# A change to a kernel

A Trainium2 kernel in raw Bass. Each change is traced through the code before it is run; then its result is given, and at the end why.

## The inputs

From the reference program:

~~~python
D_MODEL = 1024
BATCH = 1
SEQ = 512
DEPTH = 1
DEC_BATCH = 1
DEC_SEQ = 256
PAST_LEN = 128
MIX_W = D_MODEL
ATT_W = MIX_W // 2
ATT_HEADS = 4
ATT_V_DIM = ATT_W // ATT_HEADS
ATT_QK_DIM = ATT_V_DIM // 2
ROT_DIM = ATT_QK_DIM // 4
ROPE_THETA = 500000.0
Q_BLOCK = 128
M_W = MIX_W - ATT_W
M_HEADS = 4
M_HEAD_DIM = M_W // M_HEADS
M_CHUNK = 128
CONV_K = 5
N_GATES = 4 * M_HEADS
SPLITS = (ATT_W, ATT_W, ATT_W, M_W, M_W, M_W, M_W, N_GATES)
PROJ_W = sum(SPLITS)
SPLIT_AT = tuple(sum(SPLITS[:j + 1]) for j in range(len(SPLITS) - 1))
PEER_HEADS = 8
PEER_QDIM = 256
PEER_HALF = PEER_QDIM // 2
N_KEYS = 128
N_EXPERTS = N_KEYS * N_KEYS
PEER_TOPK = 16
PEER_BLOCK = 128
PLE_DIM = 256
EPS = 1e-6
kernel_name = "hymba_diffattn_mlstm_peer_encoder"
_drawn_inputs = setup_inputs
def setup_inputs(seed: int = 0) -> dict:
    key = jax.random.key(seed)
    ks = jax.random.split(key, 24)
    f32 = jnp.float32
    nrm = lambda k, shape, scale: jax.random.normal(k, shape, f32) * scale
    gain = lambda k, shape: 1.0 + 0.02 * jax.random.normal(k, shape, f32)
    f_bias = jnp.linspace(3.0, 6.0, M_HEADS, dtype=f32)
    zb = jnp.zeros((M_HEADS,), f32)
    gate_off = jnp.stack([zb, f_bias, zb, f_bias])
    gate_bias = (0.1 * jax.random.normal(ks[6], (DEPTH, 4, M_HEADS), f32) + gate_off).reshape(DEPTH, N_GATES)
    return {
        "x_prompt": nrm(ks[0], (BATCH, SEQ, D_MODEL), 1.0),
        "x_sample": nrm(ks[1], (DEC_BATCH, DEC_SEQ, D_MODEL), 1.0),
        "p_prompt": nrm(ks[2], (DEPTH, BATCH, SEQ, PLE_DIM), 1.0),
        "p_sample": nrm(ks[3], (DEPTH, DEC_BATCH, DEC_SEQ, PLE_DIM), 1.0),
        "norm_mix": gain(ks[4], (DEPTH, D_MODEL)),
        "w_in": nrm(ks[5], (DEPTH, D_MODEL, PROJ_W), D_MODEL ** -0.5),
        "gate_bias": gate_bias,
        "conv_qk": nrm(ks[7], (DEPTH, CONV_K, 2 * M_W), CONV_K ** -0.5),
        "lambda_qk": nrm(ks[8], (DEPTH, 4, ATT_QK_DIM), 0.1),
        "attn_gain": gain(ks[9], (DEPTH, ATT_V_DIM)),
        "mlstm_gain": gain(ks[10], (DEPTH, M_W)),
        "w_out": nrm(ks[11], (DEPTH, MIX_W, D_MODEL), MIX_W ** -0.5),
        "norm_ffn": gain(ks[12], (DEPTH, D_MODEL)),
        "peer_wq": nrm(ks[13], (DEPTH, D_MODEL, PEER_HEADS * PEER_QDIM), D_MODEL ** -0.5),
        "peer_subkeys": nrm(ks[14], (DEPTH, PEER_HEADS, 2, N_KEYS, PEER_HALF), PEER_HALF ** -0.5),
        "peer_u": nrm(ks[15], (DEPTH, N_EXPERTS, D_MODEL), D_MODEL ** -0.5),
        "peer_v": nrm(ks[16], (DEPTH, N_EXPERTS, D_MODEL), PEER_HEADS ** -0.5),
        "norm_ple": gain(ks[17], (DEPTH, D_MODEL)),
        "ple_w_gate": nrm(ks[18], (DEPTH, D_MODEL, D_MODEL), D_MODEL ** -0.5),
        "ple_w_proj": nrm(ks[19], (DEPTH, PLE_DIM, D_MODEL), PLE_DIM ** -0.5),
        "norm_final": gain(ks[20], (D_MODEL,)),
    }
def setup_inputs(seed=0):
    import zlib
    import numpy as np
    out = dict(_drawn_inputs(seed))
    spreads = {}
    factors = {'attn_gain': 9.719,
     'mlstm_gain': 8.529,
     'norm_ffn': 9.068,
     'norm_ple': 64.0,
     'norm_final': 8.674}
    for name, (base, spread) in spreads.items():
        noise = np.random.default_rng([zlib.crc32(name.encode()), seed]).standard_normal(out[name].shape)
        drawn = base * np.exp(spread * noise) if base else spread * noise
        out[name] = __import__('jax').numpy.asarray(drawn.astype(out[name].dtype))
    for name, factor in factors.items():
        out[name] = (out[name] * factor).astype(out[name].dtype)
    return out
~~~

## The kernel

This version passes the check below. Parts that the changes do not touch are left out, as marked.

~~~python
from contextlib import ExitStack
import concourse.bass as bass
from concourse import mybir
ALU = mybir.AluOpType
ACT = mybir.ActivationFunctionType
AX = mybir.AxisListType
F32 = mybir.dt.float32
U32 = mybir.dt.uint32
BF16 = mybir.dt.bfloat16
P = 128
D = 1024
DC = D // P
NT = 6
TOK = NT * P
SEQS = [(0, 4), (4, 2)]
H = 4
# ... lines 17 to 19 left out
PH = 8
K16 = 16
NSLOT = PH * K16
EPS = 1e-6
LAM_INIT = 0.2
NEG = -3.0e38
NK = 128
TU = 8
ND = NT - 1
# ... lines 29 to 43 stand in the diff
GATE0 = 3584
NIN = len(BLOCKS)
def hymba_layer(nc, x_a, x_b, pT_a, pT_b, norm_mix, w_in, gate_w, gate_b, conv_w, lambda_qk, attn_gain,
                mlstm_gain, w_out, norm_ffn, peer_wq, subkeysT, uT, peer_u, peer_v, norm_ple,
                ple_w_gate, ple_w_proj, norm_final, rope, y_a, y_b):
    ctx = ExitStack()
    with ctx:
        def sb(name, shape, dt=F32):
            return ctx.enter_context(nc.sbuf_tensor(name, shape, dt))
        def sem(name):
            return ctx.enter_context(nc.semaphore(name))
        WORDS = 48640
        arena = sb("arena", [P, WORDS])
        def view(at, *dims):
            n = 1
            for d in dims:
                n *= d
            assert at + n <= WORDS, (at, dims)
            v = arena[:, at:at + n]
            if len(dims) == 2:
                return v.rearrange("p (a b) -> p a b", a=dims[0])
            if len(dims) == 3:
                return v.rearrange("p (a b c) -> p a b c", a=dims[0], b=dims[1])
            return v
        X = view(0, NT, D)
        HT_AT = NT * D
        hT = view(HT_AT, DC, TOK)
        catT = hT
        W_AT = HT_AT + DC * TOK
        W = view(W_AT, 2, DC, 512)
        FREE = W_AT + 2 * DC * 512
# ... lines 75 to 77 left out
        at = FREE + 2 * H * (516 + 260)
        mT = view(at, 2 * H, TOK)
        att = view(at, NT, H * P)
        at += 2 * H * TOK
        vm = view(at, NT, H, P + 1)
        at += NT * H * (P + 1)
        mo = view(at, NT, H * P)
        at += NT * H * P
        av = view(at, NT, H * P)
        at += NT * H * P
        wsA = view(at, 2, 4, 512)
        wsB = view(at + 4096, 2, 2, 256)
        hn = view(at, 2, D)
        junk = view(at + 2 * D, D)
        stg = view(at + 3 * D, 2, 512)
        prob = view(at, 2, 2, 512)
        comb = view(at + 2048, 2, 512)
        combT = view(at + 3072, 2, 512)
        at += 2 * 4 * 512 + 2 * 2 * 256
        wbc = view(at, D)
        at += D
# ... lines 99 to 104 left out
        sel = view(4 * D, 2 * H, P)[0:36]
        assert at <= WORDS, at
        R1 = HT_AT
        uf = view(R1, 4, DC * NK)
        ubf = arena[:, R1 + 4 * D:R1 + 6 * D].bitcast(BF16)
# ... lines 110 to 116 stand in the diff
        xl = xbf[:, DC * DTOK:2 * DC * DTOK].rearrange("p (c n) -> p c n", c=DC)
        S_AT = X_AT + DC * TOK
        now = view(S_AT, 2 * PH * P)
        cand = view(S_AT + 2048, PH, K16 * K16)
        onehot = view(S_AT + 4096, NSLOT, K16)
        hn2 = view(S_AT, 2, D)
        junk2 = view(S_AT + 2 * D, D)
        wbc2 = view(S_AT + 3 * D, D)
        O_AT = S_AT + 6144
        oh = view(O_AT, 2 * TU, 2, NK)
        gst_a = view(O_AT + 4096, 2, DTOK)
# ... lines 128 to 133 stand in the diff
        sst = view(O_AT + 3584, 2, NT, P)
        assert X_AT + DC * DTOK + D <= S_AT
        vf = view(G_AT, 2, GRP, D)
# ... lines 137 to 143 stand in the diff
        assert O_AT + 2 * GRP * DTOK <= E_AT
        pT = view(X_AT, 2, TOK)
        wp = view(X_AT + 2 * TOK, 2, D)
        sig = view(O_AT, 2, 512)
# ... lines 148 to 165 left out
        gw = sb("gw", [P, DC, 2, 36])
# ... lines 167 to 193 left out
        def peer_tiny(*dims, dt=F32):
            n = 1
            for d in dims:
                n *= d
            v = pk[:, kp[0]:kp[0] + n]
            kp[0] += n
            assert kp[0] <= 2740
            if dt != F32:
                v = v.bitcast(dt)
            if len(dims) == 2:
                v = v.rearrange("p (a b) -> p a b", a=dims[0])
            elif len(dims) == 3:
                v = v.rearrange("p (a b c) -> p a b c", a=dims[0], b=dims[1])
            return v
        topv = peer_tiny(PH, 2, K16)
        topi = peer_tiny(PH, 2, K16, dt=U32)
        topf = peer_tiny(PH, 2, K16)
        bestv = peer_tiny(PH, K16)
        bestc = peer_tiny(PH, K16, dt=U32)
        rank_u = peer_tiny(NSLOT, dt=U32)
        rank = peer_tiny(NSLOT)
        e1 = peer_tiny(NSLOT)
        e2 = peer_tiny(NSLOT)
        gate = peer_tiny(NSLOT)
        eT = peer_tiny(3, P)
        iota_f = peer_tiny(NK)
        idx = peer_tiny(NSLOT, dt=U32)
        idx_now = peer_tiny(RING, dt=U32)
# ... lines 222 to 228 stand in the diff
        x_ready = [sem(f"x_ready{t}") for t in range(NT)]
        w_ready = [sem(f"w_ready{i}") for i in range(2)]
        lam_ready = sem("lam_ready")
        consts_ready = sem("consts_ready")
# ... lines 233 to 260 left out
        u_ready = [sem(f"u_ready{i}") for i in range(4)]
        uh_done, u_split = sem("uh_done"), sem("u_split")
        up_done = sem("up_done")
        gelu_done = sem("gelu_done")
        ga_out = [sem("ga_out0"), sem("ga_out1")]
# ... lines 266 to 276 stand in the diff
        v_ready = [sem("v_ready0"), sem("v_ready1")]
        ga_ready = [sem("ga_ready0"), sem("ga_ready1")]
        vh_done = sem("vh_done")
        vl_done = sem("vl_done")
# ... lines 281 to 289 left out
        def x_rows(t):
            src = x_a if t < 4 else x_b
            r = (t - seq_of(t)[0]) * P
            return src[r:r + P, :]
        def row_of(w):
# ... lines 295 to 301 stand in the diff
            if not isinstance(value, int):
                eng.sem_inc(held[{nc.vector.engine: "dve", nc.gpsimd.engine: "pool", nc.scalar.engine: "act"}[eng.engine]], 1)
        w_blocks = [w_in[:, c:c + 512] for _, c in BLOCKS]
        w_blocks += [w_out[:, 512 * i:512 * i + 512] for i in range(2)]
# ... lines 306 to 317 left out
        def _(sp):
# ... lines 319 to 322 left out
            sp.dma_start(X[:, 0], x_rows(0)).then_inc(x_ready[0], 16)
            sp.dma_start(wbc, row_of(norm_mix)).then_inc(wbc_ready, 16)
            for t in range(1, NT):
                sp.dma_start(X[:, t], x_rows(t)).then_inc(x_ready[t], 16)
# ... lines 327 to 339 left out
            for t in range(NT):
                sp.dma_start(X[:, t], x_rows(t)).then_inc(x_ready[t], 16)
# ... lines 342 to 349 left out
            with sp.Fori(0, NK // 4) as i:
                for k in range(4):
                    sp.wait_ge(u_split, i * 4 + k + 1)
                    sp.dma_start(uf[:, k], uT[bass.ds(i * 4 + k, 1)].rearrange("o p n -> (o p) n")).then_inc(u_ready[k], 16)
            def load_v(g, b):
                sp.wait_ge(vl_done, g * GRP + GRP)
                sp.dma_start(vf[:, b], v_rows[:, bass.ds(g * GRP, GRP), :]).then_inc(v_ready[b], 16)
# ... lines 357 to 366 stand in the diff
            sp.wait_ge(up_done, NK + 2)
            for b in range(2):
                sp.wait_ge(ga_out[b], 16 * NK // 2 + 16)
            load_weights(1, 1)
            with sp.Fori(1, NGRP // 2) as i:
# ... lines 372 to 391 left out
        def _(pool):
# ... lines 393 to 396 left out
            g.iota(iota_f, pattern=[[1, NK]], base=0, channel_multiplier=0,
# ... lines 398 to 407 left out
            pool.sem_inc(row_used, RING)
            g.memset(sel, 0.0).then_inc(mk, 1)
            pool.wait_ge(mk, 4)
            for i in range(2 * H):
                row = 32 * (i // H) + i % H
                g.affine_select(out=sel[:, i], in_=sel[:, i], compare_op=ALU.not_equal, fill=-1.0,
                                base=-row, pattern=[[0, P]], channel_multiplier=1).then_inc(made, 1)
# ... lines 415 to 421 left out
                        sign = 1 if d == 0 else -1
                        g.affine_select(out=w, in_=w, compare_op=ALU.is_ge, fill=0.0, base=0,
                                        pattern=[[sign, P]], channel_multiplier=-sign).then_inc(w_mask, 1)
            for q in range(2 * PH):
                pool.wait_ge(ps_copied, q + 1)
                pool.dma_start(scr_s[:, :, q].rearrange("t p n -> p t n"), sst[:, q % 2]).then_inc(score_out[q % 2], 16)
# ... lines 428 to 479 stand in the diff
                for t in range(NT):
                    pe.wait_ge(N[k]["hn"], t + 1)
                    for half in range(2):
                        n = 2 * t + half
                        if n >= 2:
                            pe.wait_ge(N[k]["hT"], n - 1)
                        src = (hn if k == "mix" else hn2)[:, t % 2]
                        for c in range(4):
                            mm = nc.tensor.transpose(ps[:, half, c * P:(c + 1) * P],
                                                     src[:, (4 * half + c) * P:(4 * half + c + 1) * P], ident[:])
                        mm.then_inc(N[k]["trans"], 1)
            def contract(out, lhs, rhs, n=DC):
# ... lines 492 to 498 left out
            for kind in range(2):
                contract(ps[0:36, 2 + kind, :], lambda c: gw[:, c, kind, :], lambda c: hT[:, c, 0:512])
                contract(ps[0:36, 4 + kind, 0:256], lambda c: gw[:, c, kind, :],
# ... lines 502 to 590 left out
            def turn(m):
# ... lines 592 to 660 left out
            pe.sem_inc(up_done, 2)
            pe.sem_inc(g_mm, 2)
            def up(n, k):
                pe.wait_ge(u_split, n + 5)
                pe.wait_ge(gelu_done, n + 1)
                for c in range(DC):
                    for w, x in ((uh, xh), (uh, xl), (ul, xh)):
                        for b in range(2):
                            mm = nc.tensor.matmul(ps[:, 2 * (k % 2) + b, 0:HALF_T], w[k % 2][:, c, :],
                                                  x[:, c, b * HALF_T:(b + 1) * HALF_T],
                                                  start=(c == 0 and w is uh and x is xh),
                                                  stop=(c == DC - 1 and w is ul))
                mm.then_inc(up_done, 1)
            def gate_matrices(n, k):
                pe.wait_ge(oh_ready, n + 1)
                pe.wait_ge(g_evac, n + 1)
                for i in range(TU):
                    s = TU * (k % 2) + i
# ... lines 679 to 681 left out
            def turn_tables(t):
                pe.wait_ge(gate_ready, t + 2)
                pe.wait_ge(g_evac, t * 16 + 2)
                for i, e in enumerate((e1, e2, gate)):
                    mm = nc.tensor.transpose(ps[:, 4, i * P:(i + 1) * P], e, ident[:])
                mm.then_inc(tab_trans, 1)
            pe.wait_ge(x_split, 2)
            with pe.Fori(0, U_FIRST) as i:
                for k in range(4):
# ... lines 691 to 697 stand in the diff
                for k in range(4):
                    up(t * (4 * TILE_STEPS) + (4 * U_FIRST + UNITS + k), k)
            with pe.Fori(U_FIRST + ND * TILE_STEPS, NK // 4) as i:
                for k in range(4):
                    up(i * 4 + k, k)
            pe.wait_ge(gelu_done, NK + 2)
            pe.wait_ge(g_evac, ND * UNITS + 2)
            pe.sem_inc(dn_done, 4 * ND)
            with pe.Fori(0, NGRP // 2) as i:
                for b in range(2):
                    pe.wait_ge(vl_done, i * (2 * GRP) + (b * GRP + 3 * GRP))
                    pe.wait_ge(act_done, i * (2 * GRP) + (b * GRP + 3 * GRP))
                    for o in range(2 * ND):
                        t, half = divmod(o, 2)
                        n = i * (4 * ND) + (b * 2 * ND + o)
                        pe.wait_ge(add_done, n + (2 * ND - NBANK + 1))
                        for k in range(GRP):
                            for pa, pv in ((0, 0), (0, 1), (1, 0)):
                                mm = nc.tensor.matmul(ps[:, o % NBANK, :], abf[:, b, pa, k, t * P:(t + 1) * P],
                                                      vbf[:, b, pv, k, half * 512:half * 512 + 512],
                                                      start=(k == 0 and pa + pv == 0), stop=(k == GRP - 1 and pa == 1))
# ... lines 719 to 734 left out
        def _(act):
            a = nc.scalar
            def norm(k):
                for t in range(NT):
# ... lines 739 to 743 left out
                    a.activation(j, X[:, t], ACT.Square, accum_out=ssq[:, t:t + 1]).then_inc(N[k]["ssq"], 1)
                act.wait_ge(N[k]["var"], 1)
                a.activation(rstd, var, ACT.Sqrt).then_inc(N[k]["rstd"], 1)
            def norm_copies(k):
                for n in range(2 * NT):
                    t, half = divmod(n, 2)
                    act.wait_ge(N[k]["trans"], n + 1)
                    a.activation(hT[:, 4 * half:4 * half + 4, t * P:(t + 1) * P],
                                 ps[:, half, :].rearrange("p (c n) -> p c n", c=4), ACT.Copy).then_inc(N[k]["hT"], 1)
            norm("mix")
            norm_copies("mix")
            def qk_copy(u):
                act.wait_ge(qk_trans, u + 1)
                t, part = u % NT, u // NT
                a.activation(aT[:, H * part:H * part + H, t * P:(t + 1) * P],
                             ps[:, 6 + u % 2, :].rearrange("p (c n) -> p c n", c=4), ACT.Copy).then_inc(qk_copied, 1)
            grp = 0
            units = 0
            for name, _ in BLOCKS:
                if name in ("mq", "mk"):
                    for f in range(4):
                        for (t0, nt), dst in zip(SEQS, (preA, preB)):
                            act.wait_ge(proj_done, grp + 1)
                            c = f + (4 if name == "mk" else 0)
                            a.activation(dst[:, c, 2:2 + nt * P], ps[:, 2 + grp % 4, 0:nt * P], ACT.Copy).then_inc(proj_copied, 1)
# ... lines 769 to 777 left out
                for t in range(NT):
                    act.wait_ge(proj_done, grp + 1)
                    src = ps[:, 2 + grp % 4, :]
                    if name == "mv":
                        a.activation(vm[:, t, :, 0:P], src.rearrange("p (h e) -> p h e", h=H), ACT.Copy).then_inc(proj_copied, 1)
                    elif name == "mo":
                        a.activation(mo[:, t], src, ACT.Sigmoid).then_inc(proj_copied, 1)
                    elif name == "av":
                        a.activation(av[:, t], src, ACT.Copy).then_inc(proj_copied, 1)
                    else:
                        if units >= 2:
                            act.wait_ge(qk_trans, units - 1)
                        a.activation(stg[:, units % 2], src, ACT.Copy).then_inc(proj_copied, 1)
# ... lines 791 to 801 left out
            a.activation(acol.rearrange("p t n -> p (t n)"), ps[:, 6, 0:NT * 36], ACT.Copy).then_inc(cols_done, 1)
            a.activation(floor.rearrange("p t n -> p (t n)"), ps[:, 7, 0:NT * 36], ACT.Exp, scale=-1.0).then_inc(cols_done, 1)
            act.wait_ge(cols_done, 2)
            for h in range(H):
# ... lines 806 to 808 left out
                for j in range(NT):
                    t0, nt = seq_of(j)
                    i = j - t0
                    for d in range(2):
                        lo, hi = (i * P, nt * P) if d == 0 else (0, (i + 1) * P)
                        if nt == 4:
                            src, dst = ps[:, 2 * d, lo:hi], wsA[:, d, i, lo:hi]
                        else:
                            src, dst = ps[:, 1, 256 * d + lo:256 * d + hi], wsB[:, d, i, lo:hi]
                        r = 32 * d + h
                        a.activation(dst, src, ACT.Exp, bias=acol[:, j, r:r + 1]).then_inc(w_exp, 1)
# ... lines 820 to 831 left out
            def copy_turned(m):
# ... lines 833 to 836 left out
                a.activation(combT[:, m % 2, 0:nt * P], ps[:, 4 + m % 2, 0:nt * P], ACT.Copy).then_inc(combT_done, 1)
            def take_att(m):
                h, t = divmod(m, NT)
                act.wait_ge(att_mm, m + 1)
                a.activation(att[:, t, h * P:(h + 1) * P], ps[:, 6 + m % 2, 0:P], ACT.Copy)
# ... lines 842 to 855 left out
            for t in range(NT):
                act.wait_ge(ctrans, 2 * t + 1)
                a.activation(catT[:, 0:H, t * P:(t + 1) * P], ps[:, 0, :].rearrange("p (c n) -> p c n", c=4), ACT.Copy,
                             scale=again08).then_inc(cat_done, 1)
                act.wait_ge(ctrans, 2 * t + 2)
                for h in range(H):
                    ins = a.activation(catT[:, H + h, t * P:(t + 1) * P], ps[:, 1, h * P:(h + 1) * P], ACT.Copy,
                                       scale=mgain[:, h:h + 1])
                ins.then_inc(cat_done, 1)
# ... lines 865 to 867 left out
            for q in range(2 * PH):
                act.wait_ge(pq_done, q + 1)
                if q >= 2:
                    act.wait_ge(ps_done, q - 1)
                a.activation(qT[:, q % 2, 0:512], ps[:, 2 + 2 * (q % 2), :], ACT.Copy)
                a.activation(qT[:, q % 2, 512:TOK], ps[:, 3 + 2 * (q % 2), 0:256], ACT.Copy).then_inc(pq_copied, 1)
# ... lines 874 to 892 stand in the diff
                wait_for(act, best_ready, t + 1)
                a.activation(gate, bestv.rearrange("p a b -> p (a b)"), ACT.Exp).then_inc(gate_e, 1)
            def load_scores(t):
                wait_for(act, chosen, t)
                act.dma_start(now, scr_s[bass.ds(t, 1)].rearrange("o p q n -> (o p) (q n)")).then_inc(now_ready, 16)
            for q in range(2):
# ... lines 899 to 928 stand in the diff
                load_scores(t + 3)
                plain_gelus(t)
            tile_gelus(ND - 2, True)
            plain_gelus(ND - 2)
            tile_gelus(ND - 1, False)
            plain_gelus(ND - 1)
            def first_part_of_v(i, b):
                wait_for(act, v_ready[b], i * 16 + 16)
                for k in range(GRP):
# ... lines 938 to 947 stand in the diff
            with act.Fori(1, NGRP // 2) as i:
                for b in range(2):
                    wait_for(act, dn_done, i * (4 * ND) + (b + 1) * 2 * ND)
                    first_part_of_v(i, b)
# ... lines 952 to 962 left out
        def _(dve):
            v = nc.vector
            steps = [0]
            def link(ins):
                steps[0] += 1
                ins.then_inc(dve_step, 1)
                dve.wait_ge(dve_step, steps[0])
            def norm(k, gain, loads):
                dve.wait_ge(N[k]["ssq"], NT)
                link(v.tensor_scalar(var, ssq, 1.0 / D, EPS, ALU.mult, ALU.add))
# ... lines 973 to 975 left out
                for t in range(NT):
# ... lines 977 to 981 left out
                    v.scalar_tensor_tensor((hn if k == "mix" else hn2)[:, t % 2], X[:, t], rstd[:, t:t + 1], gain,
                                           ALU.mult, ALU.mult).then_inc(y_ready if k == "fin" else N[k]["hn"], 1)
            norm("mix", wbc, 1)
            dve.wait_ge(consts_ready, 16 * 6)
            for kind, name in enumerate(("i", "f")):
                dve.wait_ge(gates_done, kind + 1)
                v.tensor_scalar(gates[name][:, 0:512], ps[0:36, 2 + kind, :], gb[0:36, kind:kind + 1], None,
                                ALU.add).then_inc(gates_copied, 1)
                v.tensor_scalar(gates[name][:, 512:TOK], ps[0:36, 4 + kind, 0:256], gb[0:36, kind:kind + 1], None,
                                ALU.add).then_inc(gates_copied, 1)
            dve.wait_ge(gates_copied, 4)
            v.scalar_tensor_tensor(gates["e"], gates["f"], -1.0, gates["f"], ALU.mult, ALU.max).then_inc(gate_abs, 1)
            dve.wait_ge(lam_ready, 16)
            for i in range(2):
                if i:
                    dve.wait_ge(lam_sum, 1)
                v.tensor_tensor_reduce(junk_sq[:, 0:QK], lq[:, 2 * i], lq[:, 2 * i + 1], 1.0, 0.0, ALU.mult, ALU.add,
                                       lsum[:, i:i + 1]).then_inc(lam_sum, 1)
            v.tensor_scalar(again08, again, 1.0 - LAM_INIT, None, ALU.mult).then_inc(lam_done, 1)
            def convolve(c):
                dve.wait_ge(proj_copied, 2 * (c + 1))
                for k in range(5):
                    for src, dst, n in ((preA, mT[:, c, 0:512], 512), (preB, mT[:, c, 512:TOK], 256)):
                        w = convw[:, c, k:k + 1]
                        if k == 0:
                            ins = v.tensor_scalar(dst, src[:, c, 0:n], w, None, ALU.mult)
                        else:
                            ins = v.scalar_tensor_tensor(dst, src[:, c, k:k + n], w, dst, ALU.mult, ALU.add)
                    if k < 4:
                        link(ins)
                ins.then_inc(conv_done, 1)
# ... lines 1013 to 1017 left out
            def scan(dst, src, op):
                for t0, nt in SEQS:
                    cols = slice(t0 * P, (t0 + nt) * P)
                    v.tensor_tensor_scan(dst[0:32, cols], src[0:32, cols], src[0:32, cols], 0.0, op, ALU.bypass)
                    ins = v.tensor_tensor_scan(dst[32:36, cols][:, ::-1], src[32:36, cols][:, ::-1],
# ... lines 1023 to 1047 left out
            KSCALE = float(P) ** -0.5
            dve.wait_ge(cols_done, 2)
            for h in range(H):
                for j in range(NT):
# ... lines 1052 to 1056 left out
                    for d in range(2):
                        lo, hi = (i * P, nt * P) if d == 0 else (0, (i + 1) * P)
                        w = (wsA if nt == 4 else wsB)[:, d, i, lo:hi]
                        ins = v.scalar_tensor_tensor(w, ps[:, 3 + n % 2, lo:hi], KSCALE, w, ALU.mult, ALU.mult)
                    ins.then_inc(ws_ready, 1)
                for t in range(NT):
# ... lines 1063 to 1072 left out
                    ins = v.scalar_tensor_tensor(hs, num[:, 1, 0:P], rden[:, 1:2], hs, ALU.mult, ALU.add)
                    ins.then_inc(num_used, 1)
# ... lines 1075 to 1077 left out
                    v.tensor_tensor_reduce(hs, o, o, 1.0, 0.0, ALU.mult, ALU.add, mss[:, t * H + h:t * H + h + 1]).then_inc(mem_squared, 1)
            MU = NT * H
            def maxima(m):
# ... lines 1081 to 1084 left out
                v.tensor_scalar(nmax[:, m % 2], nmax[:, m % 2], QK ** -0.5, None, ALU.mult).then_inc(nm_done, 1)
            def combine(m):
# ... lines 1087 to 1097 left out
                v.scalar_tensor_tensor(comb[:, s, 0:nt * P], p1, nl, p0, ALU.mult, ALU.add).then_inc(comb_done, 1)
# ... lines 1099 to 1111 left out
            for t in range(NT):
                for arr, r in ((att, ars), (mo, mrs)):
                    x = arr[:, t].rearrange("p (h n) -> p h n", h=H)
                    v.tensor_tensor(x, x, r[:, t * H:(t + 1) * H].unsqueeze(2).to_broadcast([P, H, P]),
                                    ALU.mult).then_inc(cnorm, 1)
# ... lines 1117 to 1124 left out
            for q in range(2 * PH):
# ... lines 1126 to 1130 left out
                if q == 1:
# ... lines 1132 to 1135 left out
                    v.scalar_tensor_tensor(xn, X[:, 0], rstd[:, 0:1], wbc2, ALU.mult, ALU.mult).then_inc(xn_done, 1)
            dve.wait_ge(mk, 3)
            def choose(t):
                k = [0]
                def tlink(ins):
                    k[0] += 1
                    ins.then_inc(topk_step, 1)
                    wait_for(dve, topk_step, t * TOPK_STEPS + k[0])
                def top16(vals, inds, src):
                    tlink(v.max(vals[:, 0:8], src))
                    v.max_index(inds[:, 0:8], vals[:, 0:8], src)
                    tlink(v.match_replace(src, vals[:, 0:8], src, NEG))
                    tlink(v.max(vals[:, 8:16], src))
                    return v.max_index(inds[:, 8:16], vals[:, 8:16], src)
# ... lines 1150 to 1164 left out
                for shift, half, e in ((True, 0, e1), (False, 1, e2)):
# ... lines 1166 to 1172 left out
                    tlink(v.tensor_tensor(onehot, rank.unsqueeze(2).to_broadcast([P, NSLOT, K16]),
                                          iota16.unsqueeze(1).to_broadcast([P, NSLOT, K16]), ALU.is_equal))
                    yield
                    oh4 = onehot.rearrange("p (h j) r -> p h j r", h=PH)
                    tlink(v.tensor_tensor(oh4, oh4, topf[:, :, half].unsqueeze(2).to_broadcast([P, PH, K16, K16]), ALU.mult))
                    yield
                    tlink(v.tensor_reduce(e, onehot, AX.X, ALU.add))
                    yield
                if isinstance(t, int) and t == 0:
                    link(v.scalar_tensor_tensor(rank, e1, float(NK), e2, ALU.mult, ALU.add))
# ... lines 1183 to 1188 left out
                tlink(v.tensor_reduce(gsum, g3, AX.X, ALU.add))
                tlink(v.reciprocal(gsum, gsum))
                (v.tensor_tensor(g3, g3, gsum.unsqueeze(2).to_broadcast([P, PH, K16]), ALU.mult)).then_inc(gate_ready, 1)
                assert k[0] == TOPK_STEPS, k[0]
            def tables(t):
# ... lines 1194 to 1211 stand in the diff
                    col, s = TU * j + i, TU * (j % 2) + i
                    v.tensor_scalar(oh[:, s, 0], iota_f, eT[:, 0, col:col + 1], None, ALU.is_equal)
                    ins = v.tensor_scalar(oh[:, s, 1], iota_f, eT[:, 1, col:col + 1], eT[:, 2, col:col + 1],
                                          ALU.is_equal, ALU.mult)
                ins.then_inc(oh_ready, 1)
            def tile_gates(t, following):
                tables(t)
                steps = following
                at_exp, left = False, 4
                for j in range(P // TU):
                    build(t * 16 + j, j)
                    while steps is not None and j >= 1 and (at_exp is False or j == 13):
                        stop = next(steps, "end")
                        left -= 1
                        at_exp = at_exp or stop == "exp"
# ... lines 1227 to 1235 stand in the diff
            dve.wait_ge(gate_ready, 1)
            link(v.tensor_copy(gate0, gate))
            for _ in choose(1):
                pass
            with dve.Fori(0, ND - 1) as t:
# ... lines 1241 to 1247 stand in the diff
            def weigh(n, b, k, i):
# ... lines 1249 to 1256 stand in the diff
                v.tensor_tensor(abf[:, b, 1, k], x, abf[:, b, 0, k], ALU.subtract).then_inc(act_done, 1)
            def add_banks(n0, outs):
                for o in outs:
                    t, half = divmod(o, 2)
                    dve.wait_ge(dn_done, n0 + (o + 1 + 4 * ND))
# ... lines 1262 to 1271 stand in the diff
                for k in range(GRP):
                    if more:
                        if b == 0:
                            if k == 0:
                                wait_for(dve, dn_done, i * (4 * ND) + 4 * ND)
                            weigh(i * (2 * GRP) + (GRP + k), 1, k, i)
                        else:
# ... lines 1279 to 1285 stand in the diff
            dve.wait_ge(coef_gelu, 1)
            v.tensor_tensor(coef, coef, gate0, ALU.mult).then_inc(coef_done, 1)
            dve.wait_ge(coef_done, 1)
            dve.wait_ge(gelu_done, NK + 2)
            for b in range(2):
                dve.wait_ge(ga_out[b], 16 * NK // 2 + 16)
            with dve.Fori(0, NGRP // 2 - 1) as i:
                group(i, 0, True)
                group(i, 1, True)
# ... lines 1295 to 1301 stand in the diff
                i, t = divmod(g, NT)
                dve.wait_ge(pg_sig, g + 1)
                if g >= 2:
                    dve.wait_ge(pp_used, g - 1)
                link(v.tensor_tensor(plp[:, g % 2], ps[:, 3 + 2 * (g % 2), :], sig[:, g % 2], ALU.mult))
                x = X[:, t, 512 * i:512 * i + 512]
# ... lines 1308 to 1310 left out
def kernel(**inputs):
# ... lines 1312 to 1318 left out
    gate_w = np.zeros((D, 2, 36), w_in.dtype)
    gate_b = np.zeros((36, 2), gb.dtype)
    for d in range(2):
        for kind in range(2):
            c = 8 * d + 4 * kind
            gate_w[:, kind, 32 * d:32 * d + H] = w_in[:, GATE0 + c:GATE0 + c + H]
            gate_b[32 * d:32 * d + H, kind] = gb[c:c + H]
# ... lines 1326 to 1329 left out
    arrays = {
# ... lines 1331 to 1339 left out
        "uT": arr("peer_u")[0].reshape(NK, NK, DC, P).transpose(1, 3, 2, 0).reshape(NK, P, DC * NK),
        "peer_u": arr("peer_u")[0], "peer_v": arr("peer_v")[0], "norm_ple": arr("norm_ple")[0],
# ... lines 1342 to 1346 left out
    args = [nc.dram_tensor(k, a.shape, mybir.dt.from_np(a.dtype), kind="ExternalInput").ap() for k, a in arrays.items()]
    args += [nc.dram_tensor(k, (n, D), F32, kind="ExternalOutput").ap() for k, n in (("y_a", 4 * P), ("y_b", 2 * P))]
    hymba_layer(nc, *args)
    got = run_bass_kernel_spmd(nc, [arrays], core_ids=[0]).results[0]
    return got["y_a"].reshape(1, 4 * P, D), got["y_b"].reshape(1, 2 * P, D)
~~~

## The check

Each version is built for the chip and then run in the instruction-level simulator with its race detector on. The run must end, and the outputs must be finite and agree with the reference within bounds. A version can fail by a data race, a semaphore race, a deadlock, NaN or inf, wrong values, a read of memory that it has not written, or a refusal by the build. The simulator fills memory that was never written with NaN and refuses most reads of bytes that still belong to an earlier tile. The race detector takes semaphore waits and drains, with what follows from them, as order. Queue order serves between TensorE's matmuls and transposes, except in the row-tile case below; on another engine it does not order a compute instruction's write after an earlier compute instruction's read, whatever the distance. It also counts as data races, when nothing orders them, two engines on one PSUM bank and 32-partition quadrant, reads included; two matmuls from different row tiles of one tiling mode into one bank and quadrant; and two Pool instructions in which different Q7 cores both read or both write the same 16 partitions, the cores being counted from each operand's start partition. A wait on an engine's compute instruction covers its earlier compute instructions. Most reads of SBUF or PSUM bytes last written under another tensor's name are refused, padding included.

## Change 1, to the kernel above

~~~diff
--- before.py
+++ after.py
@@ -29,15 +29,17 @@
 DTOK = ND * P
 HALF_T = DTOK // 2
 UNITS = P // TU
-RING = 2
-PLAIN_ROWS = 6
+RING = 4
+PART = 4 * TU
 NBANK = 5
 GRP = 4
 NGRP = NK // GRP
 U_FIRST = 4
-TILE_STEPS = UNITS // 4 + 1
-TILE_ROWS = UNITS + PLAIN_ROWS
-LAST_STEPS = NK // 4 - U_FIRST - ND * TILE_STEPS
+PARTS = P // PART
+TILE_STEPS = PARTS + 1
+GATED_ROWS, PLAIN_ROWS = 5, 4
+TILE_ROWS = PARTS * GATED_ROWS + PLAIN_ROWS
+LAST_STEPS = NK // 4 - U_FIRST - ND * TILE_STEPS - 1
 assert ND * TILE_ROWS + LAST_STEPS * PLAIN_ROWS == NSLOT
 TOPK_STEPS = 48 + 2 + 25 + 10 + 1 + 2
 BLOCKS = [("mq", 1536), ("mk", 2048), ("mv", 2560), ("mo", 3072), ("aq", 0), ("ak", 512), ("av", 1024)]
@@ -110,7 +112,7 @@
         uh = [ubf[:, (2 * i) * D:(2 * i + 1) * D].rearrange("p (c n) -> p c n", c=DC) for i in range(2)]
         ul = [ubf[:, (2 * i + 1) * D:(2 * i + 2) * D].rearrange("p (c n) -> p c n", c=DC) for i in range(2)]
         G_AT = R1 + 6 * D
-        gst = view(G_AT, NK, P)
+        gst = [view(G_AT + (2 + i) * NK * PART, NK, PART) for i in range(2)]
         X_AT = G_AT + NK * P
         xbf = arena[:, X_AT:X_AT + DC * DTOK].bitcast(BF16)
         xh = xbf[:, 0:DC * DTOK].rearrange("p (c n) -> p c n", c=DC)
@@ -128,6 +130,8 @@
         E_AT = O_AT + 4096 + 2 * DTOK
         xn = view(E_AT, D)
         rows = [view(E_AT + D, D), view(X_AT + DC * DTOK, D)]
+        u_rows = rows + [view(G_AT + (GRP + i) * D, D) for i in range(2)]
+        v_rows_now = rows + [view(R1 + i * D, D) for i in range(2)]
         assert E_AT + 2 * D <= WORDS
         subk = view(O_AT, 2 * PH, P)
         qT = view(O_AT + 2048, 2, TOK)
@@ -137,7 +141,7 @@
         vbf = arena[:, G_AT + 2 * GRP * D:G_AT + 4 * GRP * D].bitcast(BF16).rearrange(
             "p (s a k n) -> p s a k n", s=2, a=2, k=GRP)
         af = [view(at, GRP, DTOK) for at in (S_AT, X_AT)]
-        gf = [view(at + GRP * DTOK, ND, GRP * P) for at in (S_AT, X_AT)]
+        gf = [view(at + GRP * DTOK, ND * PARTS, GRP * PART) for at in (S_AT, X_AT)]
         assert X_AT + 2 * GRP * DTOK <= X_AT + DC * DTOK
         abf = arena[:, O_AT:O_AT + 2 * GRP * DTOK].bitcast(BF16).rearrange(
             "p (s a k n) -> p s a k n", s=2, a=2, k=GRP)
@@ -222,7 +226,7 @@
         gate0 = peer_tiny(NSLOT)
         dots = peer_tiny(NSLOT)
         coef = peer_tiny(NSLOT)
-        dots_now = peer_tiny(UNITS)
+        dots_now = peer_tiny(PARTS * GATED_ROWS)
         gsum = peer_tiny(PH)
         iota16 = peer_tiny(K16)
         ps = ctx.enter_context(nc.psum_tensor("ps", [P, 8, 512], F32))
@@ -266,11 +270,11 @@
         chosen, tab_trans, tab_done, gate_ready = sem("chosen"), sem("tab_trans"), sem("tab_done"), sem("gate_ready")
         oh_ready = sem("oh_ready")
         g_mm, g_evac = sem("g_mm"), sem("g_evac")
-        g_out = sem("g_out")
+        g_out = [sem("g_out0"), sem("g_out1")]
         x_done, weighed = sem("x_done"), sem("weighed")
         held = {e: sem(f"held_{e}") for e in ("dve", "pool", "act")}
         idx_ready, idx_staged = sem("idx_ready"), sem("idx_staged")
-        row_ready = [sem("row_ready0"), sem("row_ready1")]
+        row_ready = [sem(f"row_ready{i}") for i in range(RING)]
         row_used = sem("row_used")
         dots_copied, dots_done, coef_gelu, coef_done, xn_done = (sem(n) for n in (
             "dots_copied", "dots_done", "coef_gelu", "coef_done", "xn_done"))
@@ -295,7 +299,7 @@
             return w.rearrange("(a n) -> a n", a=1).to_broadcast([P, D])
         scr_s = nc.dram_tensor("scr_scores", (NT, P, 2 * PH, P), F32, kind="Internal").ap()
         scr_a = nc.dram_tensor("scr_gelu", (NK, P, DTOK), F32, kind="Internal").ap()
-        scr_g = nc.dram_tensor("scr_gates", (ND, P, NK, P), F32, kind="Internal").ap()
+        scr_g = nc.dram_tensor("scr_gates", (ND * PARTS, P, NK, PART), F32, kind="Internal").ap()
         v_rows = peer_v.rearrange("(a b) d -> a b d", b=NK)
         def wait_for(eng, signal, value):
             eng.wait_ge(signal, value)
@@ -357,10 +361,12 @@
             def load_weights(g, b):
                 sp.wait_ge(act_done, g * GRP + GRP)
                 sp.dma_start(af[b], scr_a[bass.ds(g * GRP, GRP)].rearrange("k p n -> p k n")).then_inc(ga_ready[b], 16)
-                sp.dma_start(gf[b], scr_g[:, :, bass.ds(g * GRP, GRP)].rearrange("t p k n -> p t (k n)")).then_inc(ga_ready[b], 16)
-            sp.wait_ge(g_out, 16 * ND + 16)
+                sp.dma_start(gf[b], scr_g[:, :, bass.ds(g * GRP, GRP)].rearrange("s p k n -> p s (k n)")).then_inc(ga_ready[b], 16)
             load_v(0, 0)
+            sp.wait_ge(dots_done, 1)
             load_v(1, 1)
+            for b in range(2):
+                sp.wait_ge(g_out[b], 8 * ND * PARTS + 16)
             for b in range(2):
                 sp.wait_ge(ga_out[b], 16 * GRP // 2 + 16)
             load_weights(0, 0)
@@ -428,52 +434,51 @@
             pool.sem_inc(u_split, 4)
             def split_u(i, k):
                 n = i * 4 + k
-                wait_for(pool, u_ready[k], i * 16 + 16)
-                wait_for(pool, up_done, n + 1)
+                wait_for(pool, uh_done, n + 1)
                 src = uf[:, k].rearrange("p (c n) -> p c n", c=DC)
-                g.tensor_copy(uh[k % 2], src).then_inc(uh_done, 1)
-                wait_for(pool, uh_done, n + 1)
                 g.tensor_tensor(ul[k % 2], src, uh[k % 2], ALU.subtract).then_inc(u_split, 1)
-            def gather(table, r, slot, first):
+            def gather(table, into, r, slot, first):
                 wait_for(pool, row_used, r + 1)
                 g.tensor_copy(idx_now[:, slot:slot + 1], idx[:, bass.ds(r - first, 1)]).then_inc(idx_staged, 1)
                 wait_for(pool, idx_staged, r + 1)
-                g.indirect_dma_start(out=rows[slot], out_offset=None, in_=table,
+                g.indirect_dma_start(out=into[slot], out_offset=None, in_=table,
                                      in_offset=bass.IndirectOffsetOnAxis(ap=idx_now[:, slot:slot + 1], axis=0),
                                      ).then_inc(row_ready[slot], 16)
             with pool.Fori(0, U_FIRST) as i:
                 for k in range(4):
                     split_u(i, k)
             pool.wait_ge(idx_ready, 1)
-            def plain_step(i, row):
+            def step(i, row, first_slot, n_rows):
                 for k in range(4):
                     split_u(i, k)
-                    for j in ((0, 1), (2, 3), (4,), (5,))[k]:
-                        gather(peer_u, row + j, j % 2, 0)
+                    for j in range(k * n_rows // 4, (k + 1) * n_rows // 4):
+                        gather(peer_u, u_rows, row + j, (first_slot + j) % RING, 0)
             with pool.Fori(0, ND) as t:
-                with pool.Fori(0, UNITS // 4) as i:
-                    for k in range(4):
-                        split_u(t * TILE_STEPS + i + U_FIRST, k)
-                        gather(peer_u, t * TILE_ROWS + i * 4 + k, k % 2, 0)
-                plain_step(t * TILE_STEPS + (U_FIRST + UNITS // 4), t * TILE_ROWS + UNITS)
+                for p in range(PARTS):
+                    at = p * GATED_ROWS
+                    step(t * TILE_STEPS + (p + U_FIRST), t * TILE_ROWS + at, at, GATED_ROWS)
+                step(t * TILE_STEPS + (U_FIRST + PARTS), t * TILE_ROWS + PARTS * GATED_ROWS, 0, PLAIN_ROWS)
             with pool.Fori(0, LAST_STEPS) as i:
-                plain_step(i + (U_FIRST + ND * TILE_STEPS), i * PLAIN_ROWS + ND * TILE_ROWS)
+                step(i + (U_FIRST + ND * TILE_STEPS), i * PLAIN_ROWS + ND * TILE_ROWS, 0, PLAIN_ROWS)
+            for k in range(4):
+                split_u(NK // 4 - 1, k)
             pool.sem_inc(vl_done, 2 * GRP)
             def split_v(n, b, k):
                 wait_for(pool, vh_done, n + 1)
                 g.tensor_tensor(vbf[:, b, 1, k], vf[:, b, k], vbf[:, b, 0, k], ALU.subtract).then_inc(vl_done, 1)
-            for k in range(2):
-                gather(peer_v, NSLOT + k, k, NSLOT)
             for k in range(GRP):
                 split_v(k, 0, k)
+            pool.wait_ge(up_done, NK + 2)
+            for k in range(RING):
+                gather(peer_v, v_rows_now, NSLOT + k, k, NSLOT)
             with pool.Fori(0, NGRP // 2 - 1) as i:
                 for n in range(2 * GRP):
                     split_v(i * (2 * GRP) + (n + GRP), (n // GRP + 1) % 2, n % GRP)
-                    gather(peer_v, i * (2 * GRP) + (n + NSLOT + 2), n % 2, NSLOT)
+                    gather(peer_v, v_rows_now, i * (2 * GRP) + (n + NSLOT + RING), n % RING, NSLOT)
             for k in range(GRP):
                 split_v(NK - GRP + k, 1, k)
-            for n in range(NK - 2 * GRP + 2, NK):
-                gather(peer_v, NSLOT + n, n % 2, NSLOT)
+            for n in range(NK - 2 * GRP + RING, NK):
+                gather(peer_v, v_rows_now, NSLOT + n, n % RING, NSLOT)
         @block.tensor
         def _(pe):
             def norm_transposes(k):
@@ -691,7 +696,7 @@
                     up(i * 4 + k, k)
             with pe.Fori(0, ND) as t:
                 turn_tables(t)
-                with pe.Fori(0, UNITS // 4) as i:
+                with pe.Fori(0, PARTS) as i:
                     for k in range(4):
                         up(t * (4 * TILE_STEPS) + i * 4 + (k + 4 * U_FIRST), k)
                         gate_matrices(t * 16 + i * 4 + k, k)
@@ -874,19 +879,25 @@
             act.sem_inc(gelu_done, 2)
             for b in range(2):
                 act.sem_inc(ga_out[b], 16)
-            act.sem_inc(g_out, 16)
+                act.sem_inc(g_out[b], 16)
             act.sem_inc(g_evac, 2)
-            def evacuate(n, k, i):
+            def evacuate(n, k, p):
                 wait_for(act, g_mm, n + 3)
                 for b in range(2):
-                    ins = a.activation(gst[:, :, bass.ds(i * (4 * TU) + (TU * k + 4 * b), 4)].rearrange("p k t -> p t k"),
+                    ins = a.activation(gst[p % 2][:, :, TU * k + 4 * b:TU * k + 4 * b + 4].rearrange("p k t -> p t k"),
                                        ps[:, 4 + 2 * (k % 2) + b, :].rearrange("p (t k) -> p t k", t=4), ACT.Copy)
                 ins.then_inc(g_evac, 1)
-            def gelu(n, k, pairs):
+            def first_part_of_u(steps, k):
+                wait_for(act, u_ready[k], steps * 16 + 16)
+                a.activation(uh[k % 2], uf[:, k].rearrange("p (c n) -> p c n", c=DC), ACT.Copy).then_inc(uh_done, 1)
+            def gelu(step, k, cast=True):
+                n, pairs = step * 4 + k, step * 2 + k // 2
                 wait_for(act, ga_out[k % 2], pairs * 16 + 16)
                 wait_for(act, up_done, n + 3)
                 a.activation(gst_a[:, k % 2].rearrange("p (b n) -> p b n", b=2),
                              ps[:, 2 * (k % 2):2 * (k % 2) + 2, 0:HALF_T], ACT.Gelu).then_inc(gelu_done, 1)
+                if cast:
+                    first_part_of_u(step if k < 2 else step + 1, (k + 2) % 4)
                 wait_for(act, gelu_done, n + 3)
                 act.dma_start(scr_a[bass.ds(n, 1)].rearrange("o p n -> (o p) n"), gst_a[:, k % 2]).then_inc(ga_out[k % 2], 16)
             def gate_exps(t):
@@ -899,30 +910,29 @@
                 act.wait_ge(score_out[q], 16 * PH)
             act.wait_ge(x_split, 2)
             act.dma_start(now, scr_s[0].rearrange("p q n -> p (q n)")).then_inc(now_ready, 16)
+            for k in range(2):
+                first_part_of_u(0, k)
             for part in range(2):
                 with act.Fori(part * U_FIRST // 2, (part + 1) * U_FIRST // 2) as i:
                     for k in range(4):
-                        gelu(i * 4 + k, k, i * 2 + k // 2)
+                        gelu(i, k)
                 gate_exps(part)
                 if part == 0:
                     load_scores(1)
-            QT = UNITS // 4
             def tile_gelus(t, more):
-                wait_for(act, g_out, t * 16 + 16)
-                for lo, hi in ((0, QT - 1), (QT - 1, QT)):
-                    with act.Fori(lo, hi) as i:
-                        for k in range(4):
-                            gelu(t * (4 * TILE_STEPS) + i * 4 + (k + 4 * U_FIRST), k,
-                                 t * (2 * TILE_STEPS) + i * 2 + (k // 2 + 2 * U_FIRST))
-                            evacuate(t * 16 + i * 4 + k, k, i)
-                    if more and lo == 0:
+                for p in range(PARTS):
+                    wait_for(act, g_out[p % 2], t * (16 * PARTS // 2) + 16 * (p // 2 + 1))
+                    for k in range(4):
+                        gelu(t * TILE_STEPS + (p + U_FIRST), k)
+                        evacuate(t * UNITS + (4 * p + k), k, p)
+                    if more and p == PARTS - 2:
                         gate_exps(t + 2)
-                wait_for(act, g_evac, t * 16 + 18)
-                act.dma_start(scr_g[bass.ds(t, 1)].rearrange("o p k n -> (o p) k n"), gst).then_inc(g_out, 16)
+                    wait_for(act, g_evac, t * UNITS + (4 * p + 6))
+                    act.dma_start(scr_g[bass.ds(t * PARTS + p, 1)].rearrange("o p k n -> (o p) k n"), gst[p % 2],
+                                  ).then_inc(g_out[p % 2], 16)
             def plain_gelus(t):
                 for k in range(4):
-                    gelu(t * (4 * TILE_STEPS) + (4 * U_FIRST + UNITS + k), k,
-                         t * (2 * TILE_STEPS) + (2 * U_FIRST + UNITS // 2 + k // 2))
+                    gelu(t * TILE_STEPS + (U_FIRST + PARTS), k)
             load_scores(2)
             with act.Fori(0, ND - 2) as t:
                 tile_gelus(t, True)
@@ -938,10 +948,12 @@
                     a.activation(vbf[:, b, 0, k], vf[:, b, k], ACT.Copy).then_inc(vh_done, 1)
             with act.Fori(U_FIRST + ND * TILE_STEPS, NK // 4 - 1) as i:
                 for k in range(4):
-                    gelu(i * 4 + k, k, i * 2 + k // 2)
+                    gelu(i, k)
+            for b in range(2):
+                act.wait_ge(g_out[b], 8 * ND * PARTS + 16)
             first_part_of_v(0, 0)
             for k in range(4):
-                gelu(NK - 4 + k, k, NK // 2 - 2 + k // 2)
+                gelu(NK // 4 - 1, k, cast=k < 2)
             act.wait_ge(dots_done, 1)
             a.activation(coef, dots, ACT.Gelu).then_inc(coef_gelu, 1)
             first_part_of_v(0, 1)
@@ -1194,18 +1206,18 @@
                 wait_for(dve, tab_trans, t + 1)
                 v.tensor_copy(eT.rearrange("p a n -> p (a n)"), ps[:, 4, 0:3 * P]).then_inc(tab_done, 1)
                 wait_for(dve, tab_done, t + 1)
-            def dot(pairs, r, col):
-                wait_for(dve, row_ready[r % 2], pairs * 16 + 16)
-                x = rows[r % 2]
+            def dot(rounds, slot, col):
+                wait_for(dve, row_ready[slot], rounds * 16 + 16)
+                x = u_rows[slot]
                 v.tensor_tensor_reduce(x, x, xn, 1.0, 0.0, ALU.mult, ALU.add, dots_now[:, col:col + 1]).then_inc(row_used, 1)
             def keep_dots(at, n, used, turn):
                 wait_for(dve, row_used, used)
                 v.tensor_copy(dots[:, bass.ds(at, n)], dots_now[:, 0:n]).then_inc(dots_copied, 1)
                 wait_for(dve, dots_copied, turn + 1)
-            def plain_dots(row, pairs, turn):
+            def plain_dots(row, rounds, turn):
                 for j in range(PLAIN_ROWS):
-                    dot(pairs + j // 2, j, j)
-                keep_dots(row, PLAIN_ROWS, row + (PLAIN_ROWS + 2), turn)
+                    dot(rounds + j // RING, j % RING, j)
+                keep_dots(row, PLAIN_ROWS, row + (PLAIN_ROWS + RING), turn)
             def build(n, j):
                 wait_for(dve, g_mm, n + 1)
                 for i in range(TU):
@@ -1227,9 +1239,11 @@
                         if stop == "end" or (j < 12 and left == 0) or (at_exp and j < 13):
                             break
                     left = 4
-                    dot(t * (TILE_ROWS // 2) + j // 2, j, j)
-                keep_dots(t * TILE_ROWS, UNITS, t * TILE_ROWS + (UNITS + 2), t * 2)
-                plain_dots(t * TILE_ROWS + UNITS, t * (TILE_ROWS // 2) + UNITS // 2, t * 2 + 1)
+                    for r in range(j * GATED_ROWS // 4, (j + 1) * GATED_ROWS // 4):
+                        dot(t * (TILE_ROWS // RING) + r // RING, r % RING, r)
+                n = PARTS * GATED_ROWS
+                keep_dots(t * TILE_ROWS, n, t * TILE_ROWS + (n + RING), t * 2)
+                plain_dots(t * TILE_ROWS + n, t * (TILE_ROWS // RING) + n // RING, t * 2 + 1)
             dve.wait_ge(xn_done, 1)
             for _ in choose(0):
                 pass
@@ -1241,7 +1255,7 @@
                 tile_gates(t, choose(t + 2))
             tile_gates(ND - 1, None)
             with dve.Fori(0, LAST_STEPS) as i:
-                plain_dots(i * PLAIN_ROWS + ND * TILE_ROWS, i * (PLAIN_ROWS // 2) + ND * TILE_ROWS // 2, i + 2 * ND)
+                plain_dots(i * PLAIN_ROWS + ND * TILE_ROWS, i + ND * TILE_ROWS // RING, i + 2 * ND)
             v.memset(rz, 0.0).then_inc(dots_done, 1)
             v.sem_inc(act_done, 2 * GRP)
             v.sem_inc(add_done, 2 * ND)
@@ -1249,8 +1263,8 @@
                 if k == 0:
                     wait_for(dve, ga_ready[b], i * 32 + 32)
                 x = af[b][:, k]
-                x3 = x.rearrange("p (t n) -> p t n", t=ND)
-                v.tensor_tensor(x3, x3, gf[b][:, :, k * P:(k + 1) * P], ALU.mult).then_inc(weighed, 1)
+                x3 = x.rearrange("p (s n) -> p s n", s=ND * PARTS)
+                v.tensor_tensor(x3, x3, gf[b][:, :, k * PART:(k + 1) * PART], ALU.mult).then_inc(weighed, 1)
                 dve.wait_ge(weighed, n * 2 + 1)
                 v.tensor_copy(abf[:, b, 0, k], x).then_inc(weighed, 1)
                 dve.wait_ge(weighed, n * 2 + 2)
@@ -1262,10 +1276,10 @@
                     dve.wait_ge(add_done, n0 + (o + 1))
                     x = X[:, t + 1, half * 512:half * 512 + 512]
                     v.tensor_tensor(x, ps[:, o % NBANK, :], x, ALU.add).then_inc(add_done, 1)
-            def add_row(pairs, n, k):
-                wait_for(dve, row_ready[k % 2], pairs * 16 + 16)
-                wait_for(dve, row_used, n + (NSLOT + 2))
-                v.scalar_tensor_tensor(X[:, 0], rows[k % 2], coef[:, bass.ds(n, 1)], X[:, 0],
+            def add_row(rounds, n, k):
+                wait_for(dve, row_ready[k], rounds * 16 + 16)
+                wait_for(dve, row_used, n + (NSLOT + RING))
+                v.scalar_tensor_tensor(X[:, 0], v_rows_now[k], coef[:, bass.ds(n, 1)], X[:, 0],
                                        ALU.mult, ALU.add).then_inc(row_used, 1)
             OUTS = ((0, 1, 2), (3, 4, 5), (6, 7), (8, 9))
             def group(i, b, more):
@@ -1279,7 +1293,7 @@
                             if k == 0:
                                 wait_for(dve, dn_done, i * (4 * ND) + 6 * ND)
                             weigh(i * (2 * GRP) + (2 * GRP + k), 0, k, i + 1)
-                    add_row(i * GRP + (b * GRP // 2 + k // 2 + NSLOT // 2), i * (2 * GRP) + (b * GRP + k), k)
+                    add_row(i * 2 + (b + NSLOT // RING), i * (2 * GRP) + (b * GRP + k), k)
                     add_banks(i * (4 * ND) + b * 2 * ND, OUTS[k])
             for k in range(GRP):
                 weigh(k, 0, k, 0)
@@ -1295,7 +1309,7 @@
             group(NGRP // 2 - 1, 0, True)
             group(NGRP // 2 - 1, 1, False)
             dve.wait_ge(add_done, NGRP * 2 * ND + 2 * ND)
-            dve.wait_ge(row_used, 2 * NSLOT + 2)
+            dve.wait_ge(row_used, 2 * NSLOT + RING)
             v.memset(rz, 0.0).then_inc(x_done, 1)
             norm("ple", wbc2, 3)
             for g in range(2 * NT):
~~~

### Trace

1. The hunks in order, stated as facts.
 - Constants: `RING` 4, `PART` 32, `PARTS` 4, `TILE_STEPS` 5, `GATED_ROWS` 5, `PLAIN_ROWS` 4, `TILE_ROWS` 24, `LAST_STEPS` 2.
 - `gst` becomes two views of 4096 words. `u_rows` and `v_rows_now` add two slots each. `gf` becomes 20 x 128.
 - `dots_now` becomes 20 words, and `idx_now` becomes 4.
 - `g_out` becomes two semaphores, `row_ready` four. `scr_g` becomes (20, P, NK, 32).
 - SP: `load_v(0, 0)` loses its `g_out` wait, `load_v(1, 1)` gains `dots_done`, and the `g_out` waits come after.
 - Pool: the `uh` copy leaves `split_u`, gathers take a slot list, and one `split_u` step is added before `sem_inc(vl_done, 2 * GRP)`.
 - PE: the loop bound is renamed.
 - Act: `first_part_of_u` casts `uh`; `gelu`, `evacuate` and `tile_gelus` are reindexed; the tail calls `gelu(..., cast=k < 2)`.
 - DVE: dots, `weigh`, `add_row` and the final waits are renumbered.

2. Constants. DTOK is 640 and UNITS is 16. LAST_STEPS = 32 - 4 - 25 - 1 = 2, and 5 * 24 + 2 * 4 = 128, so the assert holds. The visible `peer_tiny` names from `topv` to `iota16` add to 2736 words, against 2740. The start of `kp` is left out; if it is 0 the limit holds.

3. Addresses in words. R1 = 6144, uf 6144..10240, ubf 10240..12288, G_AT = 12288, X_AT = 28672, S_AT = 34816. gst[0] is 20480..24576 and gst[1] is 24576..28672, the same words as vbf[0] and vbf[1]. u_rows[2] and u_rows[3] are 16384..18432, inside vf[1] (16384..20480). vf[0] is 12288..16384, touching neither. `load_v(1, 1)` waits for `dots_done`, which closes the u_rows overlap. Act waits for both `g_out` at 8 * 20 + 16 = 176, which is 16 + 10 * 16 each, before writing vbf. gf[1] ends at 28672 + 2560 + 2560 = 33792, where rows[1] starts.

4. v_rows_now[2] and [3] lie on uf[0] and uf[1]. Pool waits `up_done` NK + 2 before the first V gather. `up(127)` waits for `u_split` 132, hence the last split, and that split waits for the last cast. The reads of uf are ordered before the gather.

5. Does Act's cast overwrite `uh` still in use? Cast n+2 runs in `gelu` n after `wait_for(act, up_done, n + 3)`, so up n is finished. Up n waited for `u_split` n + 5, so Pool's read of that uh buffer is also finished. Pool's `ul` write n waits for `uh_done` n + 1, so it follows the same chain. The first two casts follow `score_out` and `x_split`, so the old hT words are released. The reload of uf[k] for n waits for `u_split` n + 1, which is split n - 4, itself after cast n - 4. No race is seen here.

6. Cast count. Two casts come before the loop. In `gelu(step, k)` slots 2 and 3 of this step are cast at k = 0 and 1; slots 0 and 1 of the next at k = 2 and 3. Step 0 casts 2, 3, 4, 5. Step 30 casts 122, 123, 124, 125. The tail, step 31, casts only 126 and 127, at k = 0 and 1. The total is 128, which is correct; when they happen matters in step 9.

7. Gathers. In part p, Pool gathers rows 5p + k * 5 // 4 onward, with slot (5p + j) % 4. DVE at unit j takes rows j * 5 // 4 to (j + 1) * 5 // 4, with the same slots: unit 0 row 0, unit 7 rows 8 and 9, unit 15 rows 18 and 19. Rounds are t * 6 + r // 4; the plain rows start at round 5, slot 0. The last steps start at row 120, round 30. `row_used` starts at 4 and gather r waits for r + 1, which is dot r - 4. `keep_dots` waits t * 24 + 24 after 20 dots, which matches. V rows start at round 32, and a group of four is one round.

8. Gate output. `g_evac` starts at 2; part p waits t * 16 + 4p + 6, which covers its four evacuations. `g_out[p % 2]` at t = 1, p = 0 is waited at 48, which is 16 plus two stores from tile 0. `scr_g[:, :, 4 rows]` gives 128 contiguous words per s, and `gf[b][:, :, k * 32:...]` is [P, 20, 32], matching x3. `gate_exps(t + 2)` follows unit 11; DVE reaches "exp" by j = 12, needing gate product 10 only, so no cycle forms there.

9. The tail. Can Pool finish `for k in range(4): split_u(NK // 4 - 1, k)` before Act needs it?
 - Pool at k = 2 of step 31 has n = 126 and executes `wait_for(pool, uh_done, n + 1)`, so it needs 127.
 - After step 30 Act has done 2 + 124 = 126 casts, so `uh_done` stands at 126. Splits 124 and 125 pass; split 126 waits.
 - Cast 126 is issued inside `gelu(NK // 4 - 1, 0)`. Before it, in Act's program, stands `first_part_of_v(0, 0)`, whose first act is `wait_for(act, v_ready[0], 16)`.
 - `v_ready[0]` is raised by SP in `load_v(0, 0)`, after `sp.wait_ge(vl_done, g * GRP + GRP)`, which is `vl_done >= 4`.
 - `vl_done` is raised by `pool.sem_inc(vl_done, 2 * GRP)`, which stands after all four splits of step 31, and by `split_v`, which stands later still. PE's wait of 3 * GRP for the first group (8 + 4) agrees with that preload being the only one.

10. The cycle is therefore: Pool split 126 waits for Act cast 126; Act is held at `v_ready[0]`; SP is held at `vl_done` 4; the increment is behind Pool split 126. Could another path free it? PE can run up 124 and 125, but `up` 126 waits for `u_split` 131, and `u_split` is at 4 + 126 = 130. DVE can finish its dots and raise `dots_done`, which does not touch `vl_done` or `uh_done`. SP's last uf load (127) waits for `u_split` 128, which is met, and does not help. The engines each run their own stream and wait in order, so no schedule escapes. Before the change Pool wrote `uh` itself, so its last splits did not depend on Act passing this point.

11. Weighing. Layout, ring counts, gate parts and cast ordering close on their printed waits. The tail cycle is certain on every schedule, and no earlier data race was found in the changed code. The forecast is a hang near the end of the u phase, with Act at `v_ready[0]`, SP at `vl_done` and Pool at `uh_done` 127.

Verdict before the run: it deadlocks (chance of passing: 3 in 100).

### Result

The version deadlocked.

~~~text
DeadlockException: Deadlock detected!
simulate(): machine quiescent with 23 timeline(s) still parked — deadlock:
  core 0 I-1057: parked on SemWait { wait: SyncWait { sync_type: semaphore, id: 196, ant_name: Some("uh_done"), wait_mode: sem_ge_imm, wait_value: Some(127), wait_reg: None }, receive_overhead_ns: 35 }
  core 0 I-146: parked on SemWait { wait: SyncWait { sync_type: semaphore, id: 233, ant_name: Some("vl_done"), wait_mode: sem_ge_imm, wait_value: Some(4), wait_reg: None }, receive_overhead_ns: 0 }
  core 0 I-3948: parked on SemWait { wait: SyncWait { sync_type: semaphore, id: 197, ant_name: Some("u_split"), wait_mode: sem_ge_reg, wait_value: None, wait_reg: Some("PE_tmp_3944") }, receive_overhead_ns: 12 }
  core 0 I-6604: parked on SemWait { wait: SyncWait { sync_type: semaphore, id: 228, ant_name: Some("v_ready0"), wait_mode: sem_ge_imm, wait_value: Some(16), wait_reg: None }, receive_overhead_ns: 8 }
  core 0 I-9764: parked on SemWait { wait: SyncWait { sync_type: semaphore, id: 230, ant_name: Some("ga_ready0"), wait_mode: sem_ge_imm, wait_value: Some(32), wait_reg: None }, receive_overhead_ns: 7 }
[cut]
~~~

## Trying a fix

Steps 9 and 10 found this cycle: Pool's I-1057 holds `uh_done` 127, Act's I-6604 `v_ready0` 16, SP's I-146 `vl_done` 4. PE (`u_split`) and DVE (`ga_ready0` 32) trail. The opening credit of `vl_done` guards nothing in the last splits, so it can precede them.

~~~diff
--- before.py
+++ after.py
@@ -461,7 +461,7 @@
             with pool.Fori(0, LAST_STEPS) as i:
                 step(i + (U_FIRST + ND * TILE_STEPS), i * PLAIN_ROWS + ND * TILE_ROWS, 0, PLAIN_ROWS)
+            pool.sem_inc(vl_done, 2 * GRP)
             for k in range(4):
                 split_u(NK // 4 - 1, k)
-            pool.sem_inc(vl_done, 2 * GRP)
             def split_v(n, b, k):
                 wait_for(pool, vh_done, n + 1)
~~~

SP gets its 8 credits before split 124, loads `vf[0]`, and Act reaches cast 126. `vf[0]` (12288..16384) misses `uf`, `ubf`, `u_rows` and `gst`; `load_v(1, 1)` still waits for `dots_done`. PE's first count of 12 is unchanged. The V phase has never run: its four-slot ring, the 20-part weighing and reuse of `uf` agree on paper, but a hidden race or a left-out line remains the risk. Chance of passing: 83 in 100.

The patched version passed the check.

The pass confirms that the cycle was the only fault the check met, and the V phase ran to right values; the patched version was not run on a chip. The patch cures the fault. It gives up no overlap and no part of the change: `load_v(1, 1)` keeps its `dots_done` wait, and Act keeps its `g_out` waits before it writes `vbf`. The code shows another place to mend: on Act, `first_part_of_v(0, 0)` could stand after the last four gelus, so that casts 126 and 127 come before its wait (not run). The hunks were run only together.

## Why change 1 failed

The rule that decides the case is in the code: each engine meets its own waits in program order, so an increment placed after a wait cannot help to satisfy that wait.

In the passing kernel Pool wrote `uh` itself. Split 127 needed, besides its loaded U block, only `up_done` 128, that is up 125, whose gelu credit came from step 30.

The Trainium skill's page "Trainium Architecture — The Big Picture" states that engines synchronize only through semaphores, so a chip running the failing order would hang too (not run).

The trace in hindsight. Steps 9 and 10 decided it, and the run's message bears them out. The recounts hold: 2736 of 2740 words, `g_out` 176, `u_split` 130 against the 131 that `up` 126 needs. DVE parked in the first `weigh` agrees with its dots having finished. Step 2's space sum leaned on the left-out start of `kp`; the build got past it. The overlaps, ring counts and gate parts of steps 3 to 8 are borne out by the patched version's pass, in the simulator only.

To carry over. When work that one engine did for itself moves to another engine, write out the first and last trips of both. Check that no wait standing before the producer's increment needs, directly or through other engines, an increment that the consumer gives only after its own wait for that item.
